# A change to a kernel

A Trainium2 kernel in raw Bass. Each change is traced through the code before it is run; then its result is given, and at the end why.

## The inputs

From the reference program:

~~~python
D_MODEL = 1024
BATCH = 1
SEQ = 256
DEPTH = 2
CHUNK = 64
Q_BLOCK = 128
CONV_DIM = D_MODEL // 2
CONV_WIDTH = 3
HG_HEADS = 4
HG_DK = 128
HG_DV = (D_MODEL // 2) // HG_HEADS
HG_FDIM = HG_HEADS * HG_DK
HG_WIDTH = HG_HEADS * HG_DV
SB_HEADS = 16
SB_HEAD_DIM = D_MODEL // SB_HEADS
SB_WIDTH = SB_HEADS * SB_HEAD_DIM
D_FF = 4 * D_MODEL
N_EVEN = (DEPTH + 1) // 2
N_ODD = DEPTH // 2
AB_IN = 3 * CONV_DIM + 2 * HG_FDIM + 2 * HG_WIDTH
AB_MIX = CONV_DIM + HG_WIDTH
AB_SPLITS = [CONV_DIM, 2 * CONV_DIM, 3 * CONV_DIM,
             3 * CONV_DIM + HG_FDIM, 3 * CONV_DIM + 2 * HG_FDIM,
             3 * CONV_DIM + 2 * HG_FDIM + HG_WIDTH]
EPS = 1e-6
SSM_GROUP = 16
N_GROUPS = D_MODEL // SSM_GROUP
SSM_STATE = 64
N_HEADS = 16
HEAD_DIM = D_MODEL // N_HEADS
ATTN_DIM = N_HEADS * HEAD_DIM
D_FF_2 = 4 * D_MODEL
N_A_LAYERS = DEPTH // 2
N_B_LAYERS = DEPTH - N_A_LAYERS
RMS_EPS = 1e-6
DT_MIN = 1e-3
DT_MAX = 1e-1
_drawn_inputs = setup_inputs
def setup_inputs(seed=0):
    out = dict(first_inputs(seed))
    for name, value in second_inputs(seed + 1).items():
        if name != "x":
            out[name + "_2"] = value
    return out
def setup_inputs(seed=0):
    import zlib
    import numpy as np
    out = dict(_drawn_inputs(seed))
    spreads = {}
    factors = {'norm_mix': 4.422,
     'norm_mlp': 20.273,
     'hg_norm': 64.0,
     'lb_logits': 6.332,
     'q_norm': 200.0,
     'k_norm': 200.0,
     'mix_norm_2': 60.011,
     'ssm_log_dt_2': 27.096,
     'ssm_a_re_2': 64.0,
     'ssm_a_im_2': 24.896,
     'ssm_b_re_2': 36.504,
     'ssm_b_im_2': 34.632,
     'ssm_c_re_2': 35.336,
     'ssm_c_im_2': 35.848,
     'kv_norm_2': 57.532,
     'mlp_norm_2': 31.239,
     'w_qkv': 5.119,
     'w_out_c': 5.06,
     'b_f_2': 7.678}
    for name, (base, spread) in spreads.items():
        noise = np.random.default_rng([zlib.crc32(name.encode()), seed]).standard_normal(out[name].shape)
        drawn = base * np.exp(spread * noise) if base else spread * noise
        out[name] = __import__('jax').numpy.asarray(drawn.astype(out[name].dtype))
    for name, factor in factors.items():
        out[name] = (out[name] * factor).astype(out[name].dtype)
    return out
~~~

## The kernel

This version passes the check below. Parts that the changes do not touch are left out, as marked.

~~~python
from contextlib import ExitStack
import numpy as np
import concourse.bass as bass
from concourse import mybir
F32 = mybir.dt.float32
F32R = mybir.dt.float32r
I32 = mybir.dt.int32
ALU = mybir.AluOpType
ACT = mybir.ActivationFunctionType
AX = mybir.AxisListType
P = 128
D = 1024
S = 256
KT = D // P
FF = 4 * D
CW = 2 * P
NB = S // P
EPS = 1e-6
UNITS = 6 * D // P
START_GROUPS = 4
ADA_COLS = 7 * 512 + P
MLP_CHUNKS = FF // CW
HG_HEADS = 4
HEADS = 16
HD = D // HEADS
ARENA = 24576
# ... lines 27 to 37 left out
PARAM_COLS = [("c", KT), ("ada_b", 2 * UNITS), ("norm_mix", 2 * KT), ("norm_mlp", 2 * KT), ("lb", 12),
              ("hg_norm", 4), ("conv_w", 12), ("q_norm", 1), ("k_norm", 1), ("mix_norm_2", 2 * KT),
              ("mlp_norm_2", 2 * KT), ("kv_norm_2", KT), ("final_norm_2", KT), ("ssm_d", KT), ("b_f", 1)]
Q_IN, Q_V0, Q_OUT0, Q_MLP0 = 0, 12, 14, 18
Q_QK, Q_V1, Q_OUT1, Q_MLP1 = 50, 58, 62, 66
# ... lines 43 to 48 stand in the diff
        self.sem = ctx.enter_context(nc.semaphore(name))
        self.name, self.table, self.n = name, table, 0
    def mark(self, *key):
        self.n += 1
        self.table[(self.name,) + key] = self.n
        return self.sem, 1
    def at(self, *key):
        return self.sem, self.table.get((self.name,) + key, 1)
    def last(self):
        return self.sem, self.n
# ... lines 59 to 64 left out
def write(nc, p, out, table):
    ctx = ExitStack()
    with ctx:
        pe, vec, act, pool, sp = nc.tensor, nc.vector, nc.scalar, nc.gpsimd, nc.sync
        def sb(name, shape, dt=F32):
            return ctx.enter_context(nc.sbuf_tensor(name, shape, dt))
# ... lines 71 to 79 left out
        stage = [sb(f"w_stage{s}", [P, 2048]) for s in range(2)]
        whi = [sb(f"w_hi{s}", [P, 2048], F32R) for s in range(2)]
        wlo = [sb(f"w_lo{s}", [P, 2048], F32R) for s in range(2)]
        ada = sb("ada_stage", [P, 4, KT * P])
        ada_rows = sb("ada_rows", [P, 4, P])
        cpad = sb("c_padded", [P, KT, 32])
        mod = sb("mod", [P, 2 * UNITS])
        ident = sb("ident", [P, P])
# ... lines 88 to 93 stand in the diff
        jt = sb("rotate", [P, P])
        rstd = sb("rstd", [P, S])
        gain = sb("gain", [P, KT])
        small = sb("small", [P, 64])
        arena = sb("arena", [P, ARENA])
# ... lines 99 to 104 left out
        PS = ctx.enter_context(nc.psum_tensor("PS", [P, 4096], F32))
        act_y = act_a
        par = {}
# ... lines 108 to 111 left out
        def bank(b, n=512):
            return PS[:, b * 512:b * 512 + n]
# ... lines 114 to 122 left out
        par_here, par2_here, x_here = sem("params_here"), sem("params2_here"), sem("x_here")
# ... lines 124 to 126 left out
        pool_step = signal("gpsimd_step")
        w_lo = signal("w_lo_ready")
        vec_mod = signal("modulation_ready")
        vec_norm = signal("vector_norm_step")
        vec_out = signal("vector_evacuated")
        vec_mlp = signal("vector_mlp_step")
        vec_mix = signal("vector_mixer_step")
# ... lines 134 to 136 left out
        act_out = signal("scalar_evacuated")
        act_mlp = signal("scalar_mlp_step")
        act_mix = signal("scalar_mixer_step")
        w_used = signal("w_used")
        ada_read = signal("ada_stage_read")
# ... lines 142 to 144 left out
        pe_mix = signal("tensor_mixer_step")
        sgn, nsgn = small[:, 40:41], small[:, 41:42]
        u0, vt0 = carve(24 * S, NB * 512)
        u0 = u0.rearrange("p (m t) -> p m t", m=24)
        vt0 = vt0.rearrange("p (b n) -> p b n", b=NB)
# ... lines 150 to 155 left out
        vt2 = vt2.rearrange("p (b n) -> p b n", b=NB)
        squares0 = arena[:, 0:KT * S].rearrange("p (k t) -> p k t", k=KT)
        masks = [arena[:, ARENA - 1024 + n * P:ARENA - 1024 + (n + 1) * P] for n in range(8)]
        adaf = ada[:].rearrange("p s n -> p (s n)")
        squares_ssm = adaf[:, 2048:4096].rearrange("p (k t) -> p k t", k=KT)
# ... lines 161 to 166 stand in the diff
            pool.memset(eps[:], EPS)
            pool.memset(one[:], 1.0)
            pool.memset(halfpi[:], float(np.pi / 2)).then_inc(*pool_step.mark())
            pool.wait_ge(*pool_step.last())
            pool.affine_select(out=ident[:], in_=ident[:], compare_op=ALU.not_equal, fill=1.0, base=0,
# ... lines 172 to 174 left out
            pool.wait_ge(*pool_step.last())
            pool.affine_select(out=jt[:], in_=jt[:], compare_op=ALU.not_equal, fill=1.0, base=64,
                               pattern=[[-1, P]], channel_multiplier=1).then_inc(*pool_step.mark())
            pool.wait_ge(*pool_step.last())
            pool.memset(blk[0:64, 0:64], 1.0 / HD).then_inc(*pool_step.mark())
            pool.wait_ge(*pool_step.last())
            pool.memset(blk[64:128, 64:128], 1.0 / HD).then_inc(*consts.mark())
            pool.wait_ge(*consts.last())
# ... lines 183 to 202 left out
            pool.tensor_copy(masks[7], ident[:]).then_inc(*pool_step.mark("masks"))
# ... lines 204 to 211 left out
        def sync_group(g):
            for kh in range(2):
# ... lines 214 to 221 left out
                sp.dma_start(t.rearrange("p (a n) -> p a n", a=4), src).then_inc(here, 16)
        def pe_group(g, row_bank=7):
            if g >= START_GROUPS + 1:
                pe.wait_ge(*ada_row.at(g - 1))
            for kh in range(2):
                t, here, n = ada_slot(g, kh)
                t = t.rearrange("p (a k n) -> p a k n", a=4, k=4)
                pe.wait_ge(here, 16 * n)
                for k in range(4):
                    for a in range(4):
                        m = pe.matmul(PS[32 * a:32 * a + 32, row_bank * 512:row_bank * 512 + P],
                                      cpad[:, 4 * kh + k, :], t[:, a, k, :], start=kh == 0 and k == 0,
                                      stop=kh == 1 and k == 3, skip_group_check=True, tile_position=(0, 32 * a))
                m.then_inc(*ada_read.mark(2 * (g - START_GROUPS) + kh))
        def act_rows(g, row_bank=7):
            act.wait_ge(*ada_read.at(2 * (g - START_GROUPS) + 1))
# ... lines 238 to 250 stand in the diff
            vec.scalar_tensor_tensor(gain[:], scale_cols, 1.0, g, ALU.add, ALU.mult).then_inc(
                *vec_norm.mark(j, "gain"))
            vec.wait_ge(*vec_norm.last())
        def act_prep(q):
            s = q % 2
            act.wait_ge(w_here[s], 16 * (q // 2 + 1))
            if q >= 2:
                act.wait_ge(*w_used.at(q - 2))
            for h in range(2):
                c = slice(h * 1024, (h + 1) * 1024)
                act.activation(whi[s][:, c], stage[s][:, c], ACT.Copy).then_inc(*w_hi.mark(q, h))
        def vec_prep(q):
            s = q % 2
            for h in range(2):
                c = slice(h * 1024, (h + 1) * 1024)
                vec.wait_ge(*w_hi.at(q, h))
                vec.tensor_tensor(wlo[s][:, c], stage[s][:, c], whi[s][:, c].bitcast(F32),
                                  ALU.subtract).then_inc(*w_lo.mark(q, h))
        def pe_up(q, o_of, token_major=False, wide=False, lo_of=None, norm=None, free=False):
            s = q % 2
            wh = whi[s][:].rearrange("p (k n) -> p k n", k=KT)
            wl = wlo[s][:].rearrange("p (k n) -> p k n", k=KT)
            h_hi, h_lo = (hh_wide, hl_wide) if wide else (hh, hl)
            pe.wait_ge(*w_lo.at(q, 0))
            for t in range(2):
                o, c = o_of(t), slice(t * P, (t + 1) * P)
                for k in range(KT):
                    if t == 0 and k == KT // 2:
                        pe.wait_ge(*w_lo.at(q, 1))
                    if t == 0 and lo_of is not None:
                        pe.wait_ge(*lo_of(k))
                    for n, (w, a) in enumerate(((wh, h_hi), (wh, h_lo), (wl, h_hi))):
                        first, last = k == 0 and n == 0, k == KT - 1 and n == 2
                        if token_major:
                            m = pe.matmul(o, a[:, k, c], w[:, k, :], start=first, stop=last)
                        else:
                            m = pe.matmul(o, w[:, k, c], a[:, k, :], start=first, stop=last)
                    if t == 1 and free and k < KT - 1:
                        m.then_inc(*h_free.mark(q, k))
                if t == 1:
                    m.then_inc(*w_used.mark(q))
                if norm is not None:
                    (pe_strips, pe_sum)[t](norm)
        def half_bank(q):
            return lambda t: PS[:, q % 2 * 512 + t * S:q % 2 * 512 + (t + 1) * S]
        def pe_gemm(q0, n, evacuated, token_major=False, lo_of=None, norm=None, after=None, free=False):
            for i in range(n):
                q = q0 + i
                if i >= 2:
                    pe.wait_ge(*evacuated(q - 2))
                pe_up(q, half_bank(q), token_major, lo_of=lo_of if i == 0 else None,
                      norm=norm if i == 0 else None, free=free and i == n - 1)
                if after is not None and i in after:
                    after[i]()
        def act_copies(q0, n, dst, token_major=False, scale=None, before_last=None):
            for i in range(n):
                q = q0 + i
                act_prep(q + 1)
                if i == n - 1 and before_last is not None:
                    before_last()
                act.wait_ge(*w_used.at(q))
                if scale is not None:
                    for b in range(NB):
                        m = act.activation(dst[:, b, i * CW:(i + 1) * CW], bank(q % 2)[:, b * S:(b + 1) * S],
                                           ACT.Copy, scale=scale[:, b:b + 1])
                else:
                    o = dst[:, :, i * CW:(i + 1) * CW] if token_major else dst[:, 2 * i:2 * i + 2, :]
                    m = act.activation(o, bank(q % 2).rearrange("p (a t) -> p a t", a=2), ACT.Copy)
                m.then_inc(*act_out.mark(q))
        def vec_scaled(q0, n, dst, scale=None, before=None, after=None):
# ... lines 321 to 360 left out
        def added(j, q0):
            return lambda q: vec_norm.at(j, "x", 2 * (q - q0) + 1)
        def preps(prep, q0, n):
            for q in range(q0, q0 + n):
                prep(q + 1)
# ... lines 366 to 448 left out
        def pe_mlp(l, j, groups=None, between=None):
# ... lines 450 to 461 left out
            def down(q, c):
# ... lines 463 to 465 left out
                pe.wait_ge(*vec_mlp.at(l, c, "lo"))
                for kk in range(2):
                    pe.wait_ge(*w_lo.at(q, kk))
                    a_h, a_l = ah[:, kk * S:(kk + 1) * S], al[:, kk * S:(kk + 1) * S]
                    for n in range(KT):
                        cc = slice(n * P, (n + 1) * P)
                        for i, (w, a) in enumerate(((wh, a_h), (wh, a_l), (wl, a_h))):
                            m = pe.matmul(PS[:, n * S:(n + 1) * S], w[:, kk, cc], a,
                                          start=c == 0 and kk == 0 and n % 2 == 0 and i == 0, stop=False,
                                          skip_group_check=True)
                m.then_inc(*w_used.mark(q))
            if l < 2:
                pe.wait_ge(*vec_norm.at(j, "shift lo"))
            up(q0, 0)
            for c in range(MLP_CHUNKS):
# ... lines 481 to 491 stand in the diff
            q0 = MLP_AT[l]
            def square(c):
                act.wait_ge(*vec_mlp.at(l, c, "evacuated"))
                if l < 2:
# ... lines 496 to 499 left out
                    act.wait_ge(*act_mlp.last())
                act.activation(act_a[:], act_a[:], ACT.Square).then_inc(*act_mlp.mark(l, c, "squared"))
            def split(c, q_before):
                act.wait_ge(*w_used.at(q_before))
                act.wait_ge(*act_mlp.at(l, c, "squared"))
                act.activation(ah[:], act_a[:], ACT.Copy).then_inc(*act_mlp.mark(l, c, "hi"))
# ... lines 506 to 509 left out
            for c in range(MLP_CHUNKS - 1):
                q = q0 + 2 * c + 1
                split(c, q - 1)
# ... lines 513 to 526 stand in the diff
            def evacuate(q, c):
                vec.wait_ge(*w_used.at(q))
                if c:
                    vec.wait_ge(*vec_mlp.at(l, c - 1, "lo"))
# ... lines 531 to 537 left out
            def split(c):
                vec.wait_ge(*act_mlp.at(l, c, "hi"))
                vec.tensor_tensor(al[:], act_a[:], ah[:].bitcast(F32), ALU.subtract).then_inc(
# ... lines 541 to 556 left out
        def vec_mlp_end(l, j, gate, g=None):
            vec.wait_ge(*w_used.at(MLP_AT[l] + 2 * MLP_CHUNKS - 1))
            for n in range(KT + 2):
                if n < KT:
                    vec.scalar_tensor_tensor(x[:, n, :], PS[:, n * S:(n + 1) * S],
                                             gate[:, n:n + 1] if gate is not None else one[:],
                                             x[:, n, :], ALU.mult, ALU.add).then_inc(*vec_norm.mark(j, "x", n))
                if n >= 2 and g is not None:
                    vec_tile_lo(j, n - 2, g)
        def act_mlp_end(j, g):
            for k in range(KT):
# ... lines 568 to 575 stand in the diff
        sc0h = sc0.rearrange("p (h t) -> p h t", h=HG_HEADS)
        sc1h = sc1[:, 0:512].rearrange("p (h t) -> p h t", h=HG_HEADS)
        hqf = u0[:, 12:16, :].rearrange("p h t -> p (h t)")
        hg_ex = small[:, 28:40]
# ... lines 580 to 651 stand in the diff
            lb, oml, tmp, ex = small[:, 16:20], small[:, 20:24], small[:, 24:28], hg_ex
            vec.tensor_tensor(tmp, lg[:, 0:4], lg[:, 4:8], ALU.max).then_inc(*vec_mix.mark())
# ... lines 654 to 661 stand in the diff
            settle()
            vec.tensor_tensor(tmp, tmp, ex[:, 8:12], ALU.add).then_inc(*vec_mix.mark())
            settle()
            vec.reciprocal(tmp, tmp).then_inc(*vec_mix.mark())
# ... lines 666 to 679 stand in the diff
                for b, dst in ((0, sc0h[:, :, 0:P]), (1, sc1h)):
# ... lines 681 to 688 stand in the diff
                def seg(t):
                    return t.rearrange("p (n a c) -> p n a c", a=2, c=c)
                left_total = seg(pre)[:, :, 0, c - 1:c].to_broadcast([P, n, c])
                right_total = seg(pre)[:, :, 1, c - 1:c].to_broadcast([P, n, c])
                settle()
                if lev >= 2:
                    vec.wait_ge(*pe_mix.at("hgrn scores", lev - 2))
                vec.tensor_tensor(seg(q_)[:, :, 1, :], seg(hqf)[:, :, 1, :], seg(pre)[:, :, 1, :],
# ... lines 697 to 745 stand in the diff
                                  ALU.subtract).then_inc(*vec_mix.mark("hgrn lo", m))
        def qkv_bank(i, t):
# ... lines 748 to 754 stand in the diff
                if i >= 2:
                    pe.wait_ge(*act_out.at(q - 2))
                width = S + 2 if i < 8 else S
# ... lines 758 to 768 stand in the diff
                if i == 0:
                    act_part(2)
                    act_root(2)
                if i == 7:
                    for k in range(KT):
                        act.wait_ge(*vec_norm.at(2, "normed", k))
                        act_wait_free(q, k)
                        act.activation(hh[:, k, :], xn[:, k, :], ACT.Identity, bias=shift[:, k:k + 1]).then_inc(
                            *act_norm.mark(2, "hi in full", k))
                if i < 8:
                    act.wait_ge(*vec_out.at(q))
                    for t in range(2):
                        o = qk1[:, 2 * i + t, :]
                        m = act.activation(o, o, ACT.Identity, bias=shift_out(i)[:, t:t + 1])
                else:
# ... lines 784 to 791 stand in the diff
                vec_prep(q + 1)
                if i == 0:
                    vec_rstd(2)
                if i == 7:
                    for k in range(KT):
                        vec.wait_ge(*act_norm.at(2, "hi in full", k))
                        vec.scalar_tensor_tensor(hl[:, k, :], xn[:, k, :], shift[:, k:k + 1],
                                                 hh[:, k, :].bitcast(F32), ALU.add, ALU.subtract).then_inc(
                            *vec_norm.mark(2, "lo in full", k))
                if i < 8:
                    vec.wait_ge(*w_used.at(q))
# ... lines 803 to 810 left out
        def pe_attend_out(name, h, w_s0, w_s1, vt):
# ... lines 812 to 814 left out
            pe.matmul(o[:, P:S], vt[:, 1, h * HD:(h + 1) * HD], w_s1, start=False, stop=True,
                      skip_group_check=True).then_inc(*pe_mix.mark(name, "out", h))
# ... lines 817 to 844 left out
        def pe_stick(side):
# ... lines 846 to 1265 left out
            def settle():
                vec.wait_ge(*vec_mix.last())
# ... lines 1268 to 1391 left out
            def settle():
                vec.wait_ge(*vec_mix.last())
# ... lines 1394 to 1519 left out
        def act_first_modulated():
            act.wait_ge(*vec_norm.at(0, "gain"))
            for t in range(KT):
                act.activation(hh[:, t, :], xa[:, t, :], ACT.Identity, bias=mod[:, t:t + 1],
                               scale=gain[:, t:t + 1]).then_inc(*act_norm.mark(0, "hi", t))
# ... lines 1525 to 1535 left out
        def vec_first_modulated():
            for t in range(KT):
                vec.tensor_scalar(squares0[:, t, :], xa[:, t, :], gain[:, t:t + 1], mod[:, t:t + 1],
                                  ALU.mult, ALU.add).then_inc(*vec_norm.mark(0, "modulated", t))
            for t in range(KT):
                vec.wait_ge(*vec_norm.at(0, "modulated", t))
                vec.wait_ge(*act_norm.at(0, "hi", t))
                vec.tensor_tensor(hl[:, t, :], squares0[:, t, :], hh[:, t, :].bitcast(F32),
                                  ALU.subtract).then_inc(*vec_norm.mark(0, "lo", t // 2 * 2))
        gate1, gate2 = mod[:, 16:24], mod[:, 40:48]
        gate1b, gate2b = mod[:, UNITS + 16:UNITS + 24], mod[:, UNITS + 40:UNITS + 48]
        SHIFTS = {1: mod[:, 24:32], 2: mod[:, UNITS:UNITS + 8], 3: mod[:, UNITS + 24:UNITS + 32]}
        NORMS = {1: gain, 2: gain, 3: gain,
                 4: par["mix_norm_2"][:, 0:KT], 5: par["mlp_norm_2"][:, 0:KT],
                 6: par["kv_norm_2"], 7: par["mlp_norm_2"][:, KT:2 * KT],
                 8: par["final_norm_2"], 9: par["mix_norm_2"][:, KT:2 * KT]}
# ... lines 1552 to 1564 stand in the diff
                    sync_weights(g // 2)
            for q in range(2, TOTAL):
                sync_weights(q)
                for g in groups.get(q, ()):
# ... lines 1569 to 1574 stand in the diff
            pool_states_to_outputs()
            pool_ssm_toeplitz()
            pool_gates()
            pool_fox()
        def scalar_program():
            act.dma_start(ptile[:, KT:], p["params"][:, KT:]).then_inc(par2_here, 16)
            act.dma_start(x[:], p["x"]).then_inc(x_here, 16)
            act.wait_ge(par_here, 16)
            act.activation(small[:, 8:16], par["c"], ACT.Sigmoid).then_inc(*act_mix.mark("c"))
            act.wait_ge(par2_here, 16)
# ... lines 1585 to 1607 stand in the diff
            act_mlp_program(1, 3, between=act_ssm_taps)
            act.wait_ge(*pool_step.at("toeplitz"))
# ... lines 1610 to 1633 left out
        def vector_program():
# ... lines 1635 to 1637 left out
            vec.wait_ge(par_here, 16)
            vec.wait_ge(*act_mix.at("c"))
            vec.wait_ge(*vec_mod.last())
# ... lines 1641 to 1665 stand in the diff
            vec_mlp_program(1, 3, between=vec_ssm_taps)
            vec.wait_ge(*pool_step.at("toeplitz"))
            vec_mlp_end(1, 4, gate2b)
# ... lines 1669 to 1684 left out
        def tensor_program():
            pe.wait_ge(*consts.at())
            pe_first_norm()
            pe.wait_ge(*vec_mod.at("c"))
            for g in range(START_GROUPS):
                pe_group(g, 2 + g)
# ... lines 1691 to 1703 stand in the diff
            pe_ssm()
            pe_gemm(Q_GLU, 8, vec_out.at, free=True)
            pe_mlp(2, 5)
            pe_gemm(Q_K2, 4, vec_out.at, lo_of=lo_of(6), norm=6, after={1: pe_gates})
# ... lines 1708 to 1727 left out
def cols(v):
    v = np.asarray(v)
    return v.reshape(-1, P).T
def layout(i):
# ... lines 1732 to 1750 left out
    pv = {"c": cols(g["c"]), "ada_b": cols(g["ada_b"]), "norm_mix": cols(g["norm_mix"]),
# ... lines 1752 to 1755 left out
          "ssm_d": cols(g["ssm_d_2"]), "b_f": np.tile(g["b_f_2"], P // HEADS)[:, None]}
# ... lines 1757 to 1778 left out
~~~

## The check

Each version is built for the chip and then run in the instruction-level simulator with its race detector on. The run must end, and the outputs must be finite and agree with the reference within bounds. A version can fail by a data race, a semaphore race, a deadlock, NaN or inf, wrong values, a read of memory that it has not written, or a refusal by the build. The simulator fills memory that was never written with NaN and refuses most reads of bytes that still belong to an earlier tile. The race detector takes semaphore waits and drains, with what follows from them, as order. Queue order serves between TensorE's matmuls and transposes, except in the row-tile case below; on another engine it does not order a compute instruction's write after an earlier compute instruction's read, whatever the distance. It also counts as data races, when nothing orders them, two engines on one PSUM bank and 32-partition quadrant, reads included; two matmuls from different row tiles of one tiling mode into one bank and quadrant; and two Pool instructions in which different Q7 cores both read or both write the same 16 partitions, the cores being counted from each operand's start partition. A wait on an engine's compute instruction covers its earlier compute instructions. Most reads of SBUF or PSUM bytes last written under another tensor's name are refused, padding included.

## Change 1, to the kernel above

~~~diff
--- before.py
+++ after.py
@@ -43,6 +43,7 @@
 Q_GLU, Q_MLP2 = 98, 106
 Q_K2, Q_V2, Q_Q2, Q_OUT2, Q_MLP3 = 138, 142, 146, 150, 154
 TOTAL = 186
+FIRST = (8, 9, 6, 7, 12, 13, 2, 3, 4, 5, 0, 1, 10, 11)
 MLP_AT = (Q_MLP0, Q_MLP1, Q_MLP2, Q_MLP3)
 class Signal:
     def __init__(self, nc, ctx, table, name):
@@ -88,6 +89,7 @@
         ones = sb("ones", [P, P])
         ones_h = sb("ones_h", [P, P])
         blk = sb("ones_blk", [P, P])
+        eps16 = sb("eps_16th", [P, 1])
         eps = sb("eps", [P, 1])
         one = sb("one", [P, 1])
         halfpi = sb("halfpi", [P, 1])
@@ -161,6 +163,7 @@
         def pool_constants():
             pool.memset(ident[:], 0.0)
             pool.memset(blk[:], 0.0)
+            pool.memset(eps16[:], EPS / 16)
             pool.memset(jt[:], 0.0)
             pool.memset(ones[:], 1.0 / D)
             pool.memset(ones_h[:], 1.0 / P)
@@ -238,13 +241,13 @@
             if g >= 4:
                 act.wait_ge(*ada_col.at(g - 4))
             act.activation(ada_rows[:, g % 4, :], bank(row_bank, P), ACT.Copy).then_inc(*ada_row.mark(g))
-        def pe_columns(g):
+        def pe_columns(g, at=ADA_COLS):
             pe.wait_ge(*ada_row.at(g))
-            pe.matmul(PS[:, ADA_COLS + 4 * g:ADA_COLS + 4 * g + 4], ada_rows[:, g % 4, :], ident[:, 0:97:32],
+            pe.matmul(PS[:, at + 4 * g:at + 4 * g + 4], ada_rows[:, g % 4, :], ident[:, 0:97:32],
                       start=True, stop=True, skip_group_check=True).then_inc(*ada_col.mark(g))
-        def vec_mod_add(a0, a1):
+        def vec_mod_add(a0, a1, at=ADA_COLS):
             vec.wait_ge(*ada_col.at(a1 // 4 - 1))
-            vec.tensor_tensor(mod[:, a0:a1], PS[:, ADA_COLS + a0:ADA_COLS + a1], par["ada_b"][:, a0:a1],
+            vec.tensor_tensor(mod[:, a0:a1], PS[:, at + a0:at + a1], par["ada_b"][:, a0:a1],
                               ALU.add).then_inc(*vec_mod.mark(a1))
             vec.wait_ge(*vec_mod.last())
         def vec_gain(j, g, scale_cols):
@@ -481,11 +484,13 @@
                 if c + 1 < MLP_CHUNKS:
                     up(q0 + 2 * c + 1, c + 1)
                 down(q0 + 2 * c + 2 if c + 1 < MLP_CHUNKS else q0 + 2 * c + 1, c)
-                if groups is not None and 1 <= c <= 12:
+                if groups is not None and c:
                     if c % 2:
-                        pe_group(groups + (c - 1) // 2)
-                    else:
-                        pe_columns(groups + (c - 1) // 2)
+                        pe_group(groups + c // 2)
+                    if c % 2 == 0:
+                        pe_columns(groups + c // 2 - 1)
+                    if c == MLP_CHUNKS - 1:
+                        pe_columns(groups + c // 2)
                 if between is not None and c == 7:
                     between()
         def act_mlp_program(l, j, groups=None, between=None):
@@ -513,14 +518,16 @@
                 act_prep(q + 1)
                 square(c + 1)
                 act_prep(q + 2)
-                if groups is not None and c % 2 and c <= 11:
-                    act_rows(groups + (c - 1) // 2)
+                if groups is not None and c % 2:
+                    act_rows(groups + c // 2)
                 if between is not None and c == 7:
                     between()
             q = q0 + 2 * MLP_CHUNKS - 1
             split(MLP_CHUNKS - 1, q - 1)
             if q + 1 < TOTAL:
                 act_prep(q + 1)
+            if groups is not None:
+                act_rows(groups + MLP_CHUNKS // 2 - 1)
         def vec_mlp_program(l, j, between=None):
             q0 = MLP_AT[l]
             a2 = act_a[:].rearrange("p (a t) -> p a t", a=2)
@@ -568,8 +575,8 @@
                 act_tile_hi(j, k, g)
                 act_tile_square(j, k)
         HG0 = 24 * S + NB * 512
-        pre, suf, ql, kl, kk_, sc0, sc1, y_, t1, ql2, kl2, p_, cv = [
-            arena[:, HG0 + n * 1024:HG0 + (n + 1) * 1024] for n in range(13)]
+        pre, suf, ql, kl, kk_, sc0, sc1, y_, t1, ql2, kl2, p_, cv, t0 = [
+            arena[:, HG0 + n * 1024:HG0 + (n + 1) * 1024] for n in range(14)]
         a_b, a_c, a_h, hq, hf, hg = (u0[:, 4 * n:4 * n + 4, :] for n in range(6))
         def heads(t):
             return t.rearrange("p (h t) -> p h t", h=HG_HEADS)
@@ -580,72 +587,112 @@
         hg_keys = [(ql, kl), (ql2, kl2)]
         def score_bank(lev):
             return 4 if lev < 0 else 2 + 2 * (lev % 2)
-        def pe_hgrn(groups):
-            def block_scores(lev, key, query):
-                for b in range(NB):
-                    for h in range(HG_HEADS):
-                        cols = slice(h * S + b * P, h * S + (b + 1) * P)
-                        o = (score_bank(lev) + b) * 512 + h * P
-                        m = pe.matmul(PS[:, o:o + P], key[:, cols], query[:, cols], start=True, stop=True)
-                m.then_inc(*pe_mix.mark("hgrn scores", lev))
-            pe.wait_ge(*vec_mix.at("hgrn keys"))
-            block_scores(-1, kk_, hqf)
-            for lev in range(7):
-                if lev:
-                    pe_columns(groups + lev - 1)
-                pe_group(groups + lev)
-                q_, k_ = hg_keys[lev % 2]
+        def pool_hgrn():
+            for h in range(2):
+                pool.wait_ge(*ada_read.at(h - 2))
+            for t in (ql, kl, ql2, kl2, sc0):
+                pool.memset(t, 0.0)
+            pool.memset(sc1[:, 0:512], 0.0)
+            pool.memset(suf, 1.0).then_inc(*pool_step.mark("hgrn cleared"))
+        def pe_hgrn_level(lev):
+            if lev < 0:
+                pe.wait_ge(*vec_mix.at("hgrn keys"))
+                query, key = hqf, kk_
+            else:
+                query, key = hg_keys[lev % 2]
                 if lev >= 1:
                     pe.wait_ge(*vec_mix.at("hgrn kept", lev - 2))
                 pe.wait_ge(*vec_mix.at("hgrn scaled", lev))
-                block_scores(lev, k_, q_)
-            pe_columns(groups + 6)
-            pe_group(groups + 7)
-            pe_columns(groups + 7)
-            q_, k_ = hg_keys[1]
-            pe.wait_ge(*vec_mix.at("hgrn scaled", 7))
-            for h in range(HG_HEADS):
-                m = pe.matmul(PS[:, h * P:(h + 1) * P], k_[:, h * S:h * S + P], q_[:, h * S + P:(h + 1) * S],
-                              start=True, stop=True)
-            m.then_inc(*pe_mix.mark("hgrn far"))
+            if lev == 7:
+                for h in range(HG_HEADS):
+                    m = pe.matmul(PS[:, 3072 + h * P:3072 + (h + 1) * P], key[:, h * S:h * S + P],
+                                  query[:, h * S + P:(h + 1) * S], start=True, stop=True)
+                m.then_inc(*pe_mix.mark("hgrn far"))
+                return
+            for b in range(NB):
+                for h in range(HG_HEADS):
+                    cols = slice(h * S + b * P, h * S + (b + 1) * P)
+                    o = (score_bank(lev) + b) * 512 + h * P
+                    m = pe.matmul(PS[:, o:o + P], key[:, cols], query[:, cols], start=True, stop=True)
+            m.then_inc(*pe_mix.mark("hgrn scores", lev))
+        def first_dst(i):
+            n = FIRST[i]
+            if n < 12:
+                return u0[:, 2 * n:2 * n + 2, :]
+            return vt0[:, :, (n - 12) * CW:(n - 11) * CW]
+        MIX0_LEVELS = {4 + n: n - 1 for n in range(9)}
+        MIX0_GROUPS = {2: 4, 5: 5, 8: 6, 11: 7}
+        def pe_mixer0():
+            for i in range(14):
+                if i >= 2:
+                    pe.wait_ge(*act_out.at(i - 2))
+                pe_up(i, half_bank(i), FIRST[i] >= 12,
+                      lo_of=(lambda k: vec_norm.at(0, "lo", k // 2 * 2)) if i == 0 else None)
+                if i - 1 in MIX0_GROUPS:
+                    pe_columns(MIX0_GROUPS[i - 1])
+                if i in MIX0_LEVELS:
+                    pe_hgrn_level(MIX0_LEVELS[i])
+                if i in MIX0_GROUPS:
+                    pe_group(MIX0_GROUPS[i])
+            pe_group(8)
             pe.wait_ge(*vec_mix.at("hgrn scores"))
             for h in range(HG_HEADS):
                 o_h = PS[:, 2048 + h * S:2048 + (h + 1) * S]
                 pe.matmul(o_h, vt0[:, 0, h * P:(h + 1) * P], sc0h[:, h, :], start=True, stop=False,
                           skip_group_check=True)
-                m = pe.matmul(o_h[:, P:S], vt0[:, 1, h * P:(h + 1) * P], sc1h[:, h, :], start=False, stop=True,
-                              skip_group_check=True)
-            m.then_inc(*pe_mix.mark("hgrn out"))
-            pe.wait_ge(*act_mix.at("hgrn squares"))
-            for b in range(2):
-                m = pe.matmul(bank(2 + b), ones_h[:], ql[:, b * 512:(b + 1) * 512], start=True, stop=True)
+                pe.matmul(o_h[:, P:S], vt0[:, 1, h * P:(h + 1) * P], sc1h[:, h, :], start=False, stop=True,
+                          skip_group_check=True).then_inc(*pe_mix.mark("hgrn out", h))
+            pe_columns(8)
+            for h in range(HG_HEADS):
+                pe.wait_ge(*act_mix.at("hgrn squares", h))
+                m = pe.matmul(PS[32 * h:32 * h + 32, 1024:1024 + S], ones_h[:, 0:32], heads(ql)[:, h, :],
+                              start=True, stop=True, skip_group_check=True, tile_position=(0, 32 * h))
             m.then_inc(*pe_mix.mark("hgrn sums"))
-            pe.wait_ge(*vec_mix.at("hgrn lo", 7))
-        def act_hgrn(groups):
-            act.wait_ge(*act_out.last())
-            act.activation(hf, hf, ACT.Sigmoid).then_inc(*act_mix.mark("hgrn forget"))
-            act.activation(heads(y_), hg, ACT.Sigmoid).then_inc(*act_mix.mark("hgrn gate"))
-            act.wait_ge(*vec_mix.at("hgrn logits"))
-            act.activation(hg_ex, hg_ex, ACT.Exp).then_inc(*act_mix.mark("hgrn exp"))
-            for g in range(groups, groups + 8):
-                act_rows(g)
-            act.wait_ge(*pe_mix.at("hgrn out"))
-            act.activation(ql, PS[:, 2048:3072], ACT.Square).then_inc(*act_mix.mark("hgrn squares"))
-            act.wait_ge(*pe_mix.at("hgrn sums"))
-            act.activation(kl, PS[:, 1024:2048], ACT.Sqrt, bias=eps[:]).then_inc(*act_mix.mark("hgrn root"))
+            pe_group(9)
+            pe.wait_ge(*vec_mix.at("hgrn rstd"))
+            for h in range(HG_HEADS):
+                pe.matmul(hgrn_spread(h), ones_h[32 * h:32 * h + 32, :], kl[32 * h:32 * h + 32, 0:S], start=True,
+                          stop=True, tile_position=(32 * h, 0)).then_inc(
+                    *pe_mix.mark("hgrn spread", h))
+            pe_columns(9)
+        def hgrn_spread(h):
+            o = 1536 + h % 2 * S if h < 2 else 3072 + h % 2 * S
+            return PS[:, o:o + S]
+        def act_mixer0():
+            for i in range(14):
+                act_prep(i + 1)
+                act.wait_ge(*w_used.at(i))
+                z = bank(i % 2).rearrange("p (a t) -> p a t", a=2)
+                if i == 12 or i == 13:
+                    act.activation(heads(y_)[:, 2 * i - 24:2 * i - 22, :], z, ACT.Sigmoid).then_inc(
+                        *act_mix.mark("hgrn gate", i))
+                act.activation(first_dst(i), z, ACT.Sigmoid if i < 2 else ACT.Copy).then_inc(*act_out.mark(i))
+                if i in MIX0_GROUPS:
+                    act_rows(MIX0_GROUPS[i])
+                if i == 11:
+                    cw = par["conv_w"]
+                    act.wait_ge(*vec_mix.at("conv product"))
+                    for tap, d in ((2, cv), (1, t1), (0, t0)):
+                        for m in range(4):
+                            a = act.activation(heads(d)[:, m, :], heads(p_)[:, m, :], ACT.Copy,
+                                               scale=cw[:, 4 * tap + m:4 * tap + m + 1])
+                        a.then_inc(*act_mix.mark("conv tap", tap))
+            act_rows(8)
             act.wait_ge(*vec_mix.at("conv"))
             for m in range(4):
                 act.activation(hh[:, m, :], heads(cv)[:, m, :], ACT.Copy).then_inc(*act_mix.mark("hgrn hi", m))
-            act.wait_ge(*vec_mix.at("hgrn y"))
+            for h in range(HG_HEADS):
+                act.wait_ge(*pe_mix.at("hgrn out", h))
+                act.activation(heads(ql)[:, h, :], PS[:, 2048 + h * S:2048 + (h + 1) * S], ACT.Square).then_inc(
+                    *act_mix.mark("hgrn squares", h))
+            act.wait_ge(*pe_mix.at("hgrn sums"))
+            act.activation(kl[:, 0:S], PS[:, 1024:1024 + S], ACT.Sqrt, bias=eps16[:], scale=1 / 16).then_inc(
+                *act_mix.mark("hgrn root"))
+            act_rows(9)
             for m in range(4, 8):
+                act.wait_ge(*vec_mix.at("hgrn y", m))
                 act.activation(hh[:, m, :], heads(y_)[:, m - 4, :], ACT.Copy).then_inc(*act_mix.mark("hgrn hi", m))
-        def vec_hgrn():
-            vec.wait_ge(*act_out.at(Q_OUT0 - 1))
-            vec.memset(suf, 1.0)
-            for t in (ql, kl, ql2, kl2):
-                vec.memset(t, 0.0)
-            vec.memset(sc0, 0.0)
-            vec.memset(sc1[:, 0:512], 0.0)
+        def vec_hgrn_bounds():
             def settle():
                 vec.wait_ge(*vec_mix.last())
             lg = par["lb"]
@@ -654,8 +701,8 @@
             settle()
             vec.tensor_tensor(tmp, tmp, lg[:, 8:12], ALU.max).then_inc(*vec_mix.mark())
             settle()
-            for r in range(3):
-                vec.tensor_tensor(ex[:, 4 * r:4 * r + 4], lg[:, 4 * r:4 * r + 4], tmp, ALU.subtract).then_inc(
+            for q in range(3):
+                vec.tensor_tensor(ex[:, 4 * q:4 * q + 4], lg[:, 4 * q:4 * q + 4], tmp, ALU.subtract).then_inc(
                     *vec_mix.mark("hgrn logits"))
             vec.wait_ge(*act_mix.at("hgrn exp"))
             vec.tensor_tensor(tmp, ex[:, 0:4], ex[:, 4:8], ALU.add).then_inc(*vec_mix.mark())
@@ -666,14 +713,19 @@
             settle()
             vec.tensor_tensor(lb, ex[:, 0:4], tmp, ALU.mult).then_inc(*vec_mix.mark())
             settle()
-            vec.tensor_scalar(oml, lb, -1.0, 1.0, ALU.mult, ALU.add).then_inc(*vec_mix.mark())
-            vec.wait_ge(*act_mix.at("hgrn forget"))
-            settle()
-            for h in range(HG_HEADS):
-                vec.tensor_scalar(heads(pre)[:, h, :], hf[:, h, :], oml[:, h:h + 1], lb[:, h:h + 1],
-                                  ALU.mult, ALU.add).then_inc(*vec_mix.mark())
-            settle()
-            vec.tensor_scalar(kk_, pre, -1.0, 1.0, ALU.mult, ALU.add).then_inc(*vec_mix.mark("hgrn keys"))
+            vec.tensor_scalar(oml, lb, -1.0, 1.0, ALU.mult, ALU.add).then_inc(*vec_mix.mark("hgrn bounds"))
+        def vec_mixer0():
+            lb, oml = small[:, 16:20], small[:, 20:24]
+            def settle():
+                vec.wait_ge(*vec_mix.last())
+            def forget():
+                vec.wait_ge(*act_out.at(1))
+                vec.wait_ge(*vec_mix.at("hgrn bounds"))
+                for h in range(HG_HEADS):
+                    vec.tensor_scalar(heads(pre)[:, h, :], hf[:, h, :], oml[:, h:h + 1], lb[:, h:h + 1],
+                                      ALU.mult, ALU.add).then_inc(*vec_mix.mark())
+                settle()
+                vec.tensor_scalar(kk_, pre, -1.0, 1.0, ALU.mult, ALU.add).then_inc(*vec_mix.mark("hgrn keys"))
             def keep_scores(lev):
                 vec.wait_ge(*pe_mix.at("hgrn scores", lev))
                 mask = masks[lev if lev >= 0 else 7]
@@ -681,8 +733,7 @@
                     vec.copy_predicated(dst, mask.bitcast(I32).unsqueeze(1).to_broadcast([P, HG_HEADS, P]),
                                         bank(score_bank(lev) + b).rearrange("p (h t) -> p h t", h=HG_HEADS)
                                         ).then_inc(*vec_mix.mark("hgrn kept", lev))
-            vec.wait_ge(*pool_step.at("masks"))
-            for lev in range(8):
+            def level(lev):
                 c = 2 ** lev
                 q_, k_ = hg_keys[lev % 2]
                 n = HG_HEADS * S // (2 * c)
@@ -697,49 +748,69 @@
                                   ALU.mult).then_inc(*vec_mix.mark())
                 vec.tensor_tensor(seg(k_)[:, :, 0, :], seg(kk_)[:, :, 0, :], seg(suf)[:, :, 0, :],
                                   ALU.mult).then_inc(*vec_mix.mark("hgrn scaled", lev))
-                settle()
                 if lev < 7:
+                    settle()
                     vec.tensor_tensor(seg(suf)[:, :, 0, :], seg(suf)[:, :, 0, :], right_total,
                                       ALU.mult).then_inc(*vec_mix.mark())
                     settle()
                     vec.tensor_tensor(seg(pre)[:, :, 1, :], seg(pre)[:, :, 1, :], left_total,
                                       ALU.mult).then_inc(*vec_mix.mark())
-                    keep_scores(lev - 1)
-                else:
+            def conv_product():
+                vec.wait_ge(*act_out.at(9))
+                vec.tensor_tensor(heads(p_), a_c, a_h, ALU.mult).then_inc(*vec_mix.mark("conv product"))
+            def conv_sum():
+                for sh, tap, d in ((1, 1, t1), (2, 0, t0)):
+                    vec.wait_ge(*act_mix.at("conv tap", tap))
+                    settle()
+                    vec.tensor_tensor(heads(cv)[:, :, sh:S], heads(cv)[:, :, sh:S], heads(d)[:, :, 0:S - sh],
+                                      ALU.add).then_inc(*vec_mix.mark())
+                settle()
+                vec.tensor_tensor(heads(cv), heads(cv), a_b, ALU.mult).then_inc(*vec_mix.mark("conv"))
+            def gated(i):
+                two = slice(2 * i - 24, 2 * i - 22)
+                vec.wait_ge(*act_out.at(i))
+                vec.tensor_tensor(heads(y_)[:, two, :], heads(y_)[:, two, :], hg[:, two, :], ALU.mult).then_inc(
+                    *vec_mix.mark("hgrn gated", i))
+            for i in range(14):
+                vec_prep(i + 1)
+                if i == 2:
+                    forget()
+                if i == 3:
+                    vec.wait_ge(*pool_step.at("masks"))
+                    vec.wait_ge(*pool_step.at("hgrn cleared"))
+                if i == 4:
+                    vec.wait_ge(*act_out.at(3))
+                if 4 <= i <= 11:
+                    level(i - 4)
+                    keep_scores(i - 5)
+                if i == 10:
+                    conv_product()
+                if i == 12:
                     keep_scores(6)
+                    vec.wait_ge(*pe_mix.at("hgrn far"))
                     settle()
-                    vec.wait_ge(*pe_mix.at("hgrn far"))
-                    vec.tensor_copy(sc0h[:, :, P:S], bank(0).rearrange("p (h t) -> p h t", h=HG_HEADS)).then_inc(
+                    vec.tensor_copy(sc0h[:, :, P:S], bank(6).rearrange("p (h t) -> p h t", h=HG_HEADS)).then_inc(
                         *vec_mix.mark("hgrn scores"))
-            cw = par["conv_w"]
-            vec.tensor_tensor(heads(p_), a_c, a_h, ALU.mult).then_inc(*vec_mix.mark())
-            settle()
-            for m in range(4):
-                vec.tensor_scalar(heads(cv)[:, m, :], heads(p_)[:, m, :], cw[:, 8 + m:9 + m], None,
-                                  ALU.mult).then_inc(*vec_mix.mark())
-            for tap, sh in ((1, 1), (0, 2)):
-                settle()
-                for m in range(4):
-                    d = heads(cv)[:, m, sh:S]
-                    vec.scalar_tensor_tensor(d, heads(p_)[:, m, 0:S - sh], cw[:, 4 * tap + m:4 * tap + m + 1], d,
-                                             ALU.mult, ALU.add).then_inc(*vec_mix.mark())
-            settle()
-            vec.tensor_tensor(heads(cv), heads(cv), a_b, ALU.mult).then_inc(*vec_mix.mark("conv"))
-            vec.wait_ge(*act_mix.at("hgrn root"))
-            vec.reciprocal(kl, kl).then_inc(*vec_mix.mark())
+                    conv_sum()
+            gated(12)
+            gated(13)
             for m in range(4):
                 vec.wait_ge(*act_mix.at("hgrn hi", m))
                 vec.tensor_tensor(hl[:, m, :], heads(cv)[:, m, :], hh[:, m, :].bitcast(F32),
                                   ALU.subtract).then_inc(*vec_mix.mark("hgrn lo", m))
-            vec.wait_ge(*act_mix.at("hgrn gate"))
-            vec.tensor_tensor(heads(y_), heads(y_), hg, ALU.mult).then_inc(*vec_mix.mark())
-            settle()
+            vec.wait_ge(*vec_mix.at("hgrn gated", 13))
             for h in range(HG_HEADS):
-                vec.scalar_tensor_tensor(heads(t1)[:, h, :], PS[:, 2048 + h * S:2048 + (h + 1) * S],
-                                         par["hg_norm"][:, h:h + 1], heads(kl)[:, h, :],
-                                         ALU.mult, ALU.mult).then_inc(*vec_mix.mark())
-            settle()
-            vec.tensor_tensor(y_, y_, t1, ALU.mult).then_inc(*vec_mix.mark("hgrn y"))
+                vec.wait_ge(*pe_mix.at("hgrn out", h))
+                vec.wait_ge(*act_mix.at("hgrn squares", h))
+                vec.scalar_tensor_tensor(heads(y_)[:, h, :], PS[:, 2048 + h * S:2048 + (h + 1) * S],
+                                         par["hg_norm"][:, h:h + 1], heads(y_)[:, h, :],
+                                         ALU.mult, ALU.mult).then_inc(*vec_mix.mark("hgrn weighted", h))
+            vec.wait_ge(*act_mix.at("hgrn root"))
+            vec.reciprocal(kl[:, 0:S], kl[:, 0:S]).then_inc(*vec_mix.mark("hgrn rstd"))
+            for h in range(HG_HEADS):
+                vec.wait_ge(*pe_mix.at("hgrn spread", h))
+                vec.tensor_tensor(heads(y_)[:, h, :], heads(y_)[:, h, :], hgrn_spread(h), ALU.mult).then_inc(
+                    *vec_mix.mark("hgrn y", 4 + h))
             for m in range(4, 8):
                 vec.wait_ge(*act_mix.at("hgrn hi", m))
                 vec.tensor_tensor(hl[:, m, :], heads(y_)[:, m - 4, :], hh[:, m, :].bitcast(F32),
@@ -748,7 +819,7 @@
             return (2 * (i % 2) + t) * 512
         def qkv_view(i):
             return PS[:, i % 2 * 1024:(i % 2 + 1) * 1024].rearrange("p (a n) -> p a n", a=2)[:, :, 0:S]
-        def pe_qkv(groups):
+        def pe_qkv():
             pe.wait_ge(*vec_norm.at(2, "shift lo"))
             for i in range(12):
                 q = Q_QK + i
@@ -758,11 +829,7 @@
                 pe_up(q, lambda t: PS[:, qkv_bank(i, t):qkv_bank(i, t) + width], i >= 8, i < 8,
                       {0: lo_of(2), 8: lambda k: vec_norm.at(2, "lo in full", k)}.get(i), 2 if i == 0 else None,
                       i == 7)
-                if i % 2:
-                    pe_columns(groups + i // 2)
-                else:
-                    pe_group(groups + i // 2)
-        def act_qkv(groups, shift):
+        def act_qkv(shift):
             for i in range(12):
                 q = Q_QK + i
                 act_prep(q + 1)
@@ -784,8 +851,6 @@
                     act.wait_ge(*w_used.at(q))
                     m = act.activation(vt1[:, :, (i - 8) * CW:(i - 7) * CW], qkv_view(i), ACT.Copy)
                 m.then_inc(*act_out.mark(q))
-                if i % 2 == 0:
-                    act_rows(groups + i // 2)
         def vec_qkv(g, shift):
             for i in range(12):
                 q = Q_QK + i
@@ -1552,13 +1617,14 @@
         def sync_weights(q):
             if q >= 2:
                 sp.wait_ge(*w_lo.at(q - 2, 1))
-            sp.dma_start(stage[q % 2][:], p["w"][q:q + 1, :, :].rearrange("a p n -> (a p) n")).then_inc(
+            at = FIRST[q] if q < 14 else q
+            sp.dma_start(stage[q % 2][:], p["w"][at:at + 1, :, :].rearrange("a p n -> (a p) n")).then_inc(
                 w_here[q % 2], 16)
         def sync_program():
             sp.dma_start(par["c"], p["params"][:, 0:KT]).then_inc(par_here, 16)
-            groups = {Q_OUT0 + 1: list(range(4, 12))}
-            groups |= {Q_MLP0 + 3 + 4 * n: [12 + n] for n in range(6)}
-            groups |= {Q_QK + 2 * n: [18 + n] for n in range(6)}
+            groups = {2: [4], 4: [5], 7: [6], 10: [7], 13: [8], 14: [9]}
+            groups |= {Q_MLP0 + 2 + 4 * n: [10 + n] for n in range(8)}
+            groups |= {Q_OUT1: [18], Q_OUT1 + 1: list(range(19, 24))}
             for g in range(START_GROUPS):
                 sync_group(g)
                 if g % 2:
@@ -1569,6 +1635,7 @@
                     sync_group(g)
         def gpsimd_program():
             pool_constants()
+            pool_hgrn()
             pool_masks()
             pool_stick()
             pool_inputs_to_states()
@@ -1585,23 +1652,24 @@
             act.wait_ge(x_here, 16)
             act.wait_ge(*consts.at())
             act_first_norm()
+            act.wait_ge(*vec_mix.at("hgrn logits"))
+            act.activation(hg_ex, hg_ex, ACT.Exp).then_inc(*act_mix.mark("hgrn exp"))
             for g in range(START_GROUPS):
                 act_rows(g, 2 + g)
                 if g % 2 == 0 and g:
                     act_prep(0)
             act_first_modulated()
-            act_copies(Q_IN, 12, u0)
-            act_copies(Q_V0, 2, vt0, token_major=True)
-            act_hgrn(4)
+            act_mixer0()
             act.wait_ge(*vec_norm.at(1, "gain"))
             act_shift_hi(1, SHIFTS[1])
             act_residual(Q_OUT0, 1, NORMS[1])
-            act_mlp_program(0, 1, groups=12)
+            act_mlp_program(0, 1, groups=10)
             act.wait_ge(*vec_norm.at(2, "gain"))
             act_shift_hi(2, SHIFTS[2])
             act_mlp_end(2, NORMS[2])
-            act_qkv(18, SHIFTS[2])
-            act_stick({12: act_ssm_load, 13: act_ssm_steps, 17: act_ssm_rotations})
+            act_qkv(SHIFTS[2])
+            side = {2 * n: (lambda n=n: act_rows(18 + n, 4)) for n in range(6)}
+            act_stick(side | {12: act_ssm_load, 15: act_ssm_steps, 18: act_ssm_rotations})
             act.wait_ge(*vec_norm.at(3, "gain"))
             act_shift_hi(3, SHIFTS[3])
             act_residual(Q_OUT1, 3, NORMS[3])
@@ -1641,25 +1709,25 @@
             vec.tensor_tensor(cpad[:, :, 0], small[:, 8:16], par["c"], ALU.mult).then_inc(*vec_mod.mark("c"))
             vec.wait_ge(x_here, 16)
             vec_first_norm()
+            vec.wait_ge(par2_here, 16)
+            vec_hgrn_bounds()
             vec_prep(0)
-            vec.wait_ge(par2_here, 16)
             vec_mod_add(0, 16)
             vec_gain(0, par["norm_mix"][:, 0:KT], mod[:, 8:16])
             vec_first_modulated()
-            preps(vec_prep, Q_IN, 14)
-            vec_hgrn()
-            vec_mod_add(16, 48)
+            vec_mixer0()
+            vec_mod_add(16, 40)
             vec_gain(1, par["norm_mlp"][:, 0:KT], mod[:, 32:40])
             vec_shift_lo(1, SHIFTS[1])
             vec_residual(Q_OUT0, 1, gate1, NORMS[1])
             vec_mlp_program(0, 1)
-            vec_mod_add(48, 72)
+            vec_mod_add(40, 64)
             vec_gain(2, par["norm_mix"][:, KT:2 * KT], mod[:, UNITS + 8:UNITS + 16])
             vec_shift_lo(2, SHIFTS[2])
             vec_mlp_end(0, 2, gate2, NORMS[2])
             vec_qkv(NORMS[2], SHIFTS[2])
-            vec_mod_add(72, 96)
-            vec_stick({15: vec_ssm_angles})
+            vec_mod_add(64, 72)
+            vec_stick({11: lambda: vec_mod_add(72, 96, 5 * 512), 17: vec_ssm_angles})
             vec_gain(3, par["norm_mlp"][:, KT:2 * KT], mod[:, UNITS + 32:UNITS + 40])
             vec_shift_lo(3, SHIFTS[3])
             vec_residual(Q_OUT1, 3, gate1b, NORMS[3])
@@ -1691,13 +1759,12 @@
                 if g:
                     pe_columns(g - 1)
             pe_columns(START_GROUPS - 1)
-            pe_gemm(Q_IN, 12, act_out.at, lo_of=lambda k: vec_norm.at(0, "lo", k // 2 * 2))
-            pe_gemm(Q_V0, 2, act_out.at, token_major=True)
-            pe_hgrn(4)
-            pe_gemm(Q_OUT0, 4, added(1, Q_OUT0), free=True)
-            pe_mlp(0, 1, groups=12)
-            pe_qkv(18)
-            pe_stick({})
+            pe_mixer0()
+            pe_gemm(Q_OUT0, 4, added(1, Q_OUT0), lo_of=lambda k: vec_mix.at("hgrn lo", k), free=True)
+            pe_mlp(0, 1, groups=10)
+            pe_qkv()
+            pe_stick({2 * n + t: (lambda n=n, t=t: pe_columns(18 + n, 5 * 512) if t else pe_group(18 + n, 4))
+                      for n in range(6) for t in range(2)})
             pe_gemm(Q_OUT1, 4, added(3, Q_OUT1), free=True)
             pe_mlp(1, 3, between=pe_ssm_taps)
             pe_full(4)
~~~

### Trace

1. Hunks in order.
 - `FIRST` permutes the first 14 weight tiles.
 - `eps16` [P,1] is added.
 - `pe_columns` and `vec_mod_add` gain an `at` offset.
 - `pe_mlp`/`act_mlp_program` now carry groups up to c=15 (8 groups, not 6).
 - `t0` is added to the arena.
 - `pool_hgrn` takes over the memsets.
 - `pe_mixer0`, `act_mixer0` and `vec_mixer0` replace the gemm plus the hgrn programs, with new bank use: far in 6, sums in 2, spread in 3 and 6; out stays in 4/5.
 - `pe_qkv`/`act_qkv` lose their groups; these move to `stick` with row bank 4 and columns at 5*512.
 - The DMA schedule and the `vec_mod_add` ranges move.

2. Permutation. `FIRST` holds 0..13 once each. Trips 0,1 load tiles 8,9, so `first_dst` gives u0[16:20], which is `hf`, with Sigmoid. Trips 2,3 give `hq`, 4,5 `vt0` (token major since `FIRST[i] >= 12`), 6,7 `a_c`, 8,9 `a_h`, 10,11 `a_b`, 12,13 `hg`. Uses match: forget waits act_out(1), `conv_product` act_out(9), `gated` 12 and 13. Values line up.

3. Arena space. HG0 = 6144+1024 = 7168; 14 buffers end at 7168+14336 = 21504, below the masks at 24576-1024 = 23552. `t0` fits.

4. Does `pool_hgrn` clear bytes still in use? It waits `ada_read.at(-2)` and `at(-1)`, the marks of start group 3 (2*(3-4)+kh). The slot definition and the place of `xa` are left out, so that overlap is not decided here. The reader waits `pool_step.at("hgrn cleared")` on the last memset, which covers the earlier ones.

5. Deadlock in the mixer? PE issues level lev after `pe_up(5+lev)`. Vector at trip 4+lev runs `level(lev)` and then `keep_scores(lev-1)`, which needs PE trip 4+lev, whose `w_lo(4+lev)` was made at vector trip 3+lev. First trip: vector i=4 needs scores -1 at PE i=4; its keys come from `forget` at i=2. Middle: i=8, scores 3 at PE i=8. Last: i=12 needs far at PE i=12 with `w_lo(12)` from i=11. Scalar i=11 waits "conv product" from vector i=10, which needs scores 5 (PE i=10) and act_out(9). `act_prep(12)` stands before that wait. No cycle appears.

6. Score banks. Level -1 uses 4,5; level 0 uses 2,3; level 1 waits kept(-1), level 2 kept(0). Bank 6 takes only far. These alternations close on `pe.wait_ge(*vec_mix.at("hgrn kept", lev - 2))`.

7. Output heads. `o_h = PS[:, 2048 + h * S:...]` puts h=0 and h=1 in bank 4 (512 columns per bank), h=2,3 in bank 5. The mark is now per head: `.then_inc(*pe_mix.mark("hgrn out", h))`. Scalar waits "hgrn out",0 and reads columns 2048..2304 with Square. Does anything hold PE's h=1 matmuls back? The loop has no wait between heads, so PE writes columns 2304..2560 of bank 4, all four quadrants, while Scalar reads bank 4. The Trainium skill states that collision is by bank and quadrant, not by address, and disjoint columns do not help. The old code marked only after the last head ("hgrn out" on the final m). This is an unordered pair: wait value 1 for head 0 says nothing of head 1.

8. Same region, second pair. Vector waits "hgrn out",h and "hgrn squares",h, then reads bank 4 for h=0. Scalar, having marked squares 0, goes on to Square head 1, also in bank 4. Two engines read one bank with no order between the head-0 vector read and the head-1 scalar read. Read against read counts too.

9. Sums. Tile positions (0,32*h) share row tile 0 and write separate quadrants of bank 2; they wait on squares and on "hgrn scores". `eps16` and scale 1/16 fit: `ones_h` is 1/128 and the spread contracts 32 equal rows, 32/128 = 1/4. Reciprocal of sqrt((s+eps)/16) is 4/sqrt(s+eps), times 1/4 gives rstd. Values close, and all 128 rows of kl[:, 0:S] are written.

10. Spread. `hgrn_spread(0)` is 1536 and `(1)` is 1792, both bank 3; heads 2,3 are both in bank 6. The matmuls use `tile_position=(32 * h, 0)`, four different row tiles, each output covering 128 partitions. Nothing waits between h=0 and h=1. The skill's PSUM page says different row tiles may not access one bank at once and software must synchronise; queue order does not serve here. That is a second certain conflict, followed by Vector reading spread 0 in bank 3 while PE may be writing spread 1.

11. MLP groups. `vec_mod_add(40, 64)` waits ada_col(15) and reads bank 7. PE's c=15 trip, after `down` waits the vector's "lo" 15, runs `pe_group(17)` into row bank 7 with no wait on the vector's later read; `act_rows(17)` reads bank 7 as well. Formerly the last group was closed by `vec_mod_add(48, 72)` waiting ada_col(17). This is a further unordered pair in bank 7.

12. Ranges of `mod`: 0..40 from groups 0..9 covers gate1, shift 1 and gain 1; 40..64 covers gate2, shift 2 and gain 2 (56:64). Then 64..72 are groups 16,17, and 72..96 come from bank 5 groups 18..23. The counts agree. The inside of `pe_stick` is left out.

13. Weighing: no deadlock, space or value fault was found in the printed lines. Several bank conflicts lie open, first met at the "hgrn out" heads (Scalar reading bank 4 under PE's next head), then the row-tile spread, then bank 7 at the MLP end. They hold whatever the timing, since no wait orders them. The expected failure is a data race.

Verdict before the run: it fails with a data race (chance of passing: 4 in 100).

### Result

The version failed with a data race.

~~~text
RaceCondition: Single-core race (core 0)
READ(arena) without proper synchronization with prior op WRITE(arena) which is Activation instruction #34, but this READ is only synchronized with Activation instructions through #33.
Prior Instruction I-884 : ACT Activation wait:S[w_used]>=4 out=[dt.float32@arena_set+3584:[[24576, 128], [1, 512]]] in=[dt.float32@PS_set+512:[[4096, 128], [1, 512]], 0, 1, 0] func=ActivationFunctionType.Copy  update:S[scalar_evacuated]++1
Current Instruction I-5581 :  PE Matmult out=[dt.float32@PS_set+2304:[[4096, 128], [1, 128]]] in=[dt.float32@arena_set+3584:[[24576, 128], [1, 128]], dt.float32@arena_set+11776:[[24576, 128], [1, 128]]] start_tensor_calc=True stop_tensor_calc=True tile_size=(128, 128) tile_position=(0, 0) 
~~~

## Trying a fix

The matmul writes PS 2304 (bank 4) from arena 3584 and 11776: level -1, block 0, head 2, with `hqf` as query and `kk_` as key. The prior write, Scalar's copy to 3584 after `w_used` 4, is trip 3: `FIRST[3]` is 7, so `u0[:, 14:16, :]`. At trip 4 PE waits only `act_out.at(2)`; "hgrn keys" follows `act_out.at(1)`. The new `pe_mixer0` order exposed `hqf` early, so level -1 must wait `act_out.at(3)` itself; later levels get it through Vector. Other orders missing at printed places include those of steps 7 and 8 (bank 4/5 readers), step 10 (row tiles) and step 11 (bank 7). Waits per bank, one spread bank per head and a wait for column group 17 supply them. `keep_scores(6)` also runs at trips 11 and 12; the repeat goes.

~~~diff
--- before.py
+++ after.py
@@ -597,4 +597,5 @@
         def pe_hgrn_level(lev):
             if lev < 0:
+                pe.wait_ge(*act_out.at(3))
                 pe.wait_ge(*vec_mix.at("hgrn keys"))
                 query, key = hqf, kk_
@@ -657,5 +658,5 @@
             pe_columns(9)
         def hgrn_spread(h):
-            o = 1536 + h % 2 * S if h < 2 else 3072 + h % 2 * S
+            o = 1536 + 512 * h
             return PS[:, o:o + S]
         def act_mixer0():
@@ -683,5 +684,5 @@
                 act.activation(hh[:, m, :], heads(cv)[:, m, :], ACT.Copy).then_inc(*act_mix.mark("hgrn hi", m))
             for h in range(HG_HEADS):
-                act.wait_ge(*pe_mix.at("hgrn out", h))
+                act.wait_ge(*pe_mix.at("hgrn out", h | 1))
                 act.activation(heads(ql)[:, h, :], PS[:, 2048 + h * S:2048 + (h + 1) * S], ACT.Square).then_inc(
                     *act_mix.mark("hgrn squares", h))
@@ -787,5 +788,4 @@
                     conv_product()
                 if i == 12:
-                    keep_scores(6)
                     vec.wait_ge(*pe_mix.at("hgrn far"))
                     settle()
@@ -802,5 +802,5 @@
             for h in range(HG_HEADS):
                 vec.wait_ge(*pe_mix.at("hgrn out", h))
-                vec.wait_ge(*act_mix.at("hgrn squares", h))
+                vec.wait_ge(*act_mix.at("hgrn squares", h | 1))
                 vec.scalar_tensor_tensor(heads(y_)[:, h, :], PS[:, 2048 + h * S:2048 + (h + 1) * S],
                                          par["hg_norm"][:, h:h + 1], heads(y_)[:, h, :],
@@ -1722,10 +1722,9 @@
             vec_residual(Q_OUT0, 1, gate1, NORMS[1])
             vec_mlp_program(0, 1)
-            vec_mod_add(40, 64)
+            vec_mod_add(40, 72)
             vec_gain(2, par["norm_mix"][:, KT:2 * KT], mod[:, UNITS + 8:UNITS + 16])
             vec_shift_lo(2, SHIFTS[2])
             vec_mlp_end(0, 2, gate2, NORMS[2])
             vec_qkv(NORMS[2], SHIFTS[2])
-            vec_mod_add(64, 72)
             vec_stick({11: lambda: vec_mod_add(72, 96, 5 * 512), 17: vec_ssm_angles})
             vec_gain(3, par["norm_mlp"][:, KT:2 * KT], mod[:, UNITS + 32:UNITS + 40])
~~~

Scalar finishes trip 3 on `w_used` 4 and the preparation of tile 4, so PE's new wait cannot form a cycle. Spreads use banks 3 to 6, all free once "hgrn rstd" has come. Vector's wait for group 17 rests on Scalar rows that do not wait for it. The mod columns still sum to 96. The remaining risk is in left-out lines: what `pool_hgrn` clears beside `xa`, the staging slots, and banks 4 and 5 inside the stick stage. Chance of passing: 50 in 100.

The patched version passed the check.

The pass confirms the `act_out.at(3)` wait and that the set of edits checks clean; it was not run on a chip. The race is cured. The `h | 1` waits give up overlap between heads sharing a bank, and `vec_mod_add(40, 72)` holds gain 2 until column group 17. No run tested these edits, the spread banks or the dropped `keep_scores(6)` alone. Vector's `"hgrn out", h` wait is redundant.

## Why change 1 failed

The Trainium skill's architecture page gives the rule: engines synchronise only through semaphores, so a wait for one operand orders the other only if its chain covers that write too. Before the change, `act.wait_ge(*act_out.last())` stood before the "hgrn forget" Sigmoid, and the keys followed that mark. A chip can therefore read stale queries for heads 2 and 3, though `pe_up(4)` runs in between and may hide it (not run).

The trace in hindsight. Right outcome by a wrong cause: the `hq` read was missed. Step 2's "Uses match" is false: PE's level -1 lacked `act_out.at(3)`. Step 5 traced the keys only. Step 6's "Bank 6 takes only far" is false: spread heads 2 and 3 sit at 3072 and 3328. Step 7's "wait value 1" is false: eight scores marks and far precede, so it is at least 10. Step 13's "first met" at the output heads holds among the bank conflicts it lists, but the reported race is on the arena and level -1 comes earlier.

The conflicts of steps 7, 8, 10 and 11 follow from the code but went unreported. The patched version has none of them: `h | 1` waits, one spread bank per head from 3 to 6, and `vec_mod_add(40, 72)`, which waits for column group 17 before it reads bank 7. Step 11 leans partly on left-out MLP lines.

To carry over. When a block is moved earlier between the stages of a pipeline, list for each operand of each moved matmul the last trip that writes it, and check that the reading engine's waits reach that trip, directly or through the waits of other engines; a wait covering one operand may say nothing of the other.
